# A change to a kernel

A Trainium2 kernel in Tile for eight cores. Each change is traced through the code before it is run; then its result is given, and at the end why.

## The inputs

From the reference program:

~~~python
D_MODEL = 1024
BATCH = 1
SEQ = 1024
DEPTH = 2
N_MIXERS = 2
RMS_EPS = 1e-6
LN_EPS = 1e-5
GMLP_EXPAND = 2
GMLP_WIDTH = GMLP_EXPAND * D_MODEL
GMLP_CHUNK = 128
GMLP_GROUPS = 8
GMLP_GROUP_WIDTH = GMLP_WIDTH // GMLP_GROUPS
HEAD_DIM = 64
HEADS_PER_GROUP = D_MODEL // HEAD_DIM
DILATED_GROUPS = ((128, 1), (512, 4), (2048, 16))
N_DIL_GROUPS = len(DILATED_GROUPS)
ATTN_WIDTH = HEADS_PER_GROUP * HEAD_DIM
ATTN_BLOCK = 128
ROPE_THETA = 10000.0
N_A_LAYERS = (DEPTH + 1) // 2
N_B_LAYERS = DEPTH // 2
kernel_name = "hybrid_gmlp_dilated_attn_trunk"
_drawn_inputs = setup_float32
def setup_float32(seed: int = 0) -> dict:
    key = jax.random.key(0)
    ks = jax.random.split(key, 12)
    D = D_MODEL
    x = jax.random.normal(ks[0], (BATCH, SEQ, D), jnp.float32)
    norm_pre = 1.0 + 0.05 * jax.random.normal(ks[1], (DEPTH, D), jnp.float32)
    norm_post = 1.0 + 0.05 * jax.random.normal(ks[2], (DEPTH, D), jnp.float32)
    a_w_in = jax.random.normal(ks[3], (N_A_LAYERS, D, 3 * GMLP_WIDTH), jnp.float32) * D ** -0.5
    a_ln_g = 1.0 + 0.05 * jax.random.normal(ks[4], (N_A_LAYERS, GMLP_WIDTH), jnp.float32)
    a_ln_b = 0.02 * jax.random.normal(ks[5], (N_A_LAYERS, GMLP_WIDTH), jnp.float32)
    a_w_s = jax.random.normal(ks[6], (N_A_LAYERS, GMLP_GROUPS, GMLP_CHUNK, GMLP_CHUNK), jnp.float32) * GMLP_CHUNK ** -0.5
    a_b_s = 1.0 + 0.1 * jax.random.normal(ks[7], (N_A_LAYERS, GMLP_GROUPS, GMLP_CHUNK), jnp.float32)
    a_w_out = jax.random.normal(ks[8], (N_A_LAYERS, GMLP_WIDTH, D), jnp.float32) * GMLP_WIDTH ** -0.5
    b_w_in = jax.random.normal(ks[9], (N_B_LAYERS, D, N_DIL_GROUPS * 3 * ATTN_WIDTH + ATTN_WIDTH), jnp.float32) * D ** -0.5
    b_w_out = jax.random.normal(ks[10], (N_B_LAYERS, ATTN_WIDTH, D), jnp.float32) * ATTN_WIDTH ** -0.5
    return {"x": x, "norm_pre": norm_pre, "norm_post": norm_post,
            "a_w_in": a_w_in, "a_ln_g": a_ln_g, "a_ln_b": a_ln_b, "a_w_s": a_w_s,
            "a_b_s": a_b_s, "a_w_out": a_w_out, "b_w_in": b_w_in, "b_w_out": b_w_out}
def setup_float32(seed=0):
    import zlib
    import numpy as np
    out = dict(_drawn_inputs(seed))
    spreads = {}
    factors = {'a_ln_b': 5.168}
    for name, (base, spread) in spreads.items():
        noise = np.random.default_rng([zlib.crc32(name.encode()), seed]).standard_normal(out[name].shape)
        drawn = base * np.exp(spread * noise) if base else spread * noise
        out[name] = __import__('jax').numpy.asarray(drawn.astype(out[name].dtype))
    for name, factor in factors.items():
        out[name] = (out[name] * factor).astype(out[name].dtype)
    return out
def setup_inputs():
    return {k: jnp.asarray(v).astype(jnp.bfloat16) for k, v in setup_float32(0).items()}
~~~

## The kernel

This version passes the check below. Parts that the changes do not touch are left out, as marked.

~~~python
import numpy as np
import ml_dtypes
import concourse.bass as bass
from concourse import mybir
from concourse.replica_groups import get_cc_xor_peer_info
BF = mybir.dt.bfloat16
F32 = mybir.dt.float32
I32 = mybir.dt.int32
AF = mybir.ActivationFunctionType
OP = mybir.AluOpType
GROUPS = [list(range(8))]
D = 1024
S = 1024
BIG = 1e30
# ... lines 15 to 24 left out
def _tables():
    bf = ml_dtypes.bfloat16
    inv = (1.0 / (np.float32(10000.0) ** (np.arange(0, 64, 2, dtype=np.float32) / np.float32(64)))).astype(np.float32)
    ang = np.arange(S, dtype=np.float32)[:, None] * inv[None, :]
    cos = np.tile(np.cos(ang).T, (4, 1))
    sin = np.tile(np.sin(ang).T, (4, 1))
    rot = np.zeros((128, 128), np.float32)
    for h in range(2):
        for i in range(32):
            rot[h * 64 + 32 + i, h * 64 + i] = -1.0
            rot[h * 64 + i, h * 64 + 32 + i] = 1.0
    i = np.arange(128)[:, None]
    j = np.arange(128)[None, :]
    add = lambda ok: np.where(ok, 0.0, -BIG)
    cur, prev = j <= i, j >= i
    res = i % 4 == j % 4
    m01 = np.concatenate([add(prev), add(cur)], 1)
    m2 = np.concatenate([add(res), add(res & cur)], 1)
    small = np.concatenate([np.eye(128, dtype=np.float32), rot], 1).astype(bf)
    big = np.concatenate([cos, sin, m01, m2], 1).astype(bf)
    to_dil = (np.arange(32)[None, :] == i // 4).astype(np.float32)
# ... lines 46 to 52 stand in the diff
    out = outs[0]
    x = ins["x"]
    PE, ACT, DVE, POOL, SP = nc.tensor, nc.scalar, nc.vector, nc.gpsimd, nc.sync
    small_np, big_np, pair_np = _tables()
    smalld = nc.inline_tensor(small_np, name="ktabs")
    bigd = nc.inline_tensor(big_np, name="ktabb")
    paird = nc.inline_tensor(pair_np, name="ktabp")
    pid = nc.sync.partition_id()
    with tc.sbuf_pool(name="per", bufs=1) as per, tc.sbuf_pool(name="rot2", bufs=2) as r2, tc.psum_pool(name="ps", bufs=1) as psp:
        def bank(shape=(128, 512), dt=F32, tag="ps", nm="bk"):
            return psp.tile(list(shape), dt, name=nm, tag=tag, bufs=6 if tag == "ps" else 2)
# ... lines 64 to 70 stand in the diff
        wout = per.tile([128, 16, D], BF, name="wout")
        bw = per.tile([128, 8, 10, 128], BF, name="bw")
        bwo = per.tile([128, 8, D], BF, name="bwo")
        mhalf = per.tile([128, 8], F32, name="mhalf")
        POOL.memset(mhalf[:], -0.5)
        ones = per.tile([128, 128], BF, name="ones")
        POOL.memset(ones[:], 1.0)
        wide = per.tile([128, 512], BF, name="wide")
        POOL.memset(wide[:], 0.0)
# ... lines 80 to 85 stand in the diff
        s4 = [per.tile([128, 4], F32, name=f"s4{h}") for h in range(2)]
        h2T = [per.tile([128, 8, 8, 64], BF, name=f"h2T{h}") for h in range(2)]
        st = per.tile([128, 8, 6], F32, name="st")
        stall = [per.tile([128, 8, 4, 6], F32, name=f"stall{h}") for h in range(2)]
        yA = [per.tile([128, 8, 2, 64], BF, name=f"yA{h}") for h in range(2)]
        yR = [per.tile([128, 8, 2, 64], BF, name=f"yR{h}") for h in range(2)]
        h2s = [per.tile([128, 2, 4, 64], BF, name=f"h2s{h}") for h in range(2)]
        def rsqrt(pool, a, n, nm):
            y = pool.tile([128, n], F32, name="rq" + nm)
            POOL.tensor_tensor(y[:], a[:], mhalf[:, 0:n], OP.pow)
            return y
        class Exchange:
            def __init__(self, dst, pieces=1):
                self.dst = dst
                self.cm = tc.collective(replica_groups=GROUPS, shared_outs=[dst], sems=pieces)
                self.cc = self.cm.__enter__()
            def send(self, d_ap, s_ap, **kw):
                inc = self.cc.remote_dma_broadcast_einops(d_ap, s_ap, remote_sem=self.cc.sems[0], **kw)
                self.cc.wait_inc(self.cc.sems[0], inc, acquire=[self.dst])
                self.cm.__exit__(None, None, None)
            def send_pieces(self, d_aps, s_aps, **kw):
                incs = [self.cc.remote_dma_broadcast_einops(d, s, remote_sem=sem, **kw) for d, s, sem in zip(d_aps, s_aps, self.cc.sems)]
                for d, inc, sem in zip(d_aps, incs, self.cc.sems):
                    self.cc.wait_inc(sem, inc, acquire=[d])
                self.cm.__exit__(None, None, None)
        ms_cm = tc.manual_schedule(engines={mybir.EngineType.PE, mybir.EngineType.Activation, mybir.EngineType.DVE, mybir.EngineType.Pool})
        ms_cm.__enter__()
        pa_cm = tc.sbuf_pool(name="pa", bufs=1)
        pa = pa_cm.__enter__()
        pa2_cm = tc.sbuf_pool(name="pa2", bufs=2)
        pa2 = pa2_cm.__enter__()
        xn = pa.tile([128, 8, D], BF, name="xn")
        wv = pa.tile([128, 8, 256], BF, name="wv")
        wu = pa.tile([128, 8, 256], BF, name="wu")
        wz = pa.tile([128, 8, 256], BF, name="wz")
        g0 = pa.tile([128, 8], BF, name="g0")
        g0f = pa.tile([128, 8], F32, name="g0f")
        win = ins["a_w_in"]
        loads = []
        def load(dst, src):
            return SP.dma_start(dst, src)
        def big_load(dst, src):
            i = load(dst, src)
            if len(loads) >= LANES:
                tc.add_manual_dep(i.ins, loads[-LANES].ins.name, mybir.DependencyInfo(mybir.DependencyClass.Sync, mybir.DependencyReason.DATA), reason="few loads in flight")
            loads.append(i)
        def loadx(c):
            load(xn[:, c, :], x[0, c * 128:(c + 1) * 128, :])
        def loadw(t, off):
            load(t[:], win[0, :, bass.ds(pid * 256 + off, 256)].rearrange("(k p) n -> p k n", p=128))
        wsn = pa.tile([128, 128], BF, name="wsn")
        lng = pa.tile([128, 2], BF, name="lng")
        lnb = pa.tile([128, 2], BF, name="lnb")
        bsB = pa.tile([128, 128], BF, name="bsB")
        def halves(n):
            return slice(n * 64, n * 64 + 64), slice(n * 512, n * 512 + 512)
        smalls = []
        smalls.append(lambda: load(ptab[:], paird[:, :]))
        for n in range(2):
            ps_, cs = halves(n)
            smalls.append(lambda ps_=ps_, cs=cs: load(xo[0][ps_, :], x[0, bass.ds(pid * 64, 64), cs]))
            smalls.append(lambda ps_=ps_, cs=cs: load(gQ[ps_, :], ins["norm_pre"][1:2, cs].partition_broadcast(64)))
# ... lines 148 to 154 stand in the diff
            load(small[:], smalld[:, :])
            loadx(1)
            load(g0[:], ins["norm_pre"][0, :].rearrange("(k p) -> p k", p=128))
            loadx(2)
            loadw(wv, 2048)
            loadx(3)
            loadx(4)
            loadw(wz, 4096)
            loadx(5)
            loadx(6)
            loadx(7)
            load(wsn[:], ins["a_w_s"][0, 0, :, :])
            load(lng[:], ins["a_ln_g"][0, :].rearrange("(c p) -> p c", p=128))
            load(lnb[:], ins["a_ln_b"][0, :].rearrange("(c p) -> p c", p=128))
            loadw(wu, 0)
            load(bsB[:], ins["a_b_s"][0, 0:1, :].partition_broadcast(128))
        wo3 = ins["a_w_out"][0].rearrange("(k p) n -> p k n", p=128)
        for k in range(16):
            big_load(wout[:, k, :], wo3[:, k, :])
            if k % 2:
                smalls.pop(0)()
        bwin = ins["b_w_in"][0]
        JS = [0, 1, 3, 4, 6, 7, 2, 5, 8, 9]
        for j, src in enumerate(JS):
            for k in range(0, 8, 4):
                big_load(bw[:, k:k + 4, j, :], bwin[k * 128:k * 128 + 512, bass.ds(pid * 128 + src * 1024, 128)].rearrange("(k p) n -> p k n", p=128))
            if smalls:
                smalls.pop(0)()
            if j == 1:
                big_load(big[:, 0:1024], bigd[:, 0:1024])
# ... lines 185 to 190 stand in the diff
        hT = pa.tile([128, 8, S], BF, name="hT")
        vsb = pa.tile([128, 8, 256], BF, name="vsb")
        vh = pa.tile([128, 8, 256], BF, name="vh")
        DVE.tensor_copy(g0f[:], g0[:])
        def fold(t, ks, eng):
            for k in ks:
                if eng is ACT:
                    ACT.activation(t[:, k, :], t[:, k, :], AF.Copy, scale=g0f[:, k:k + 1])
                else:
                    DVE.tensor_scalar(t[:, k, :], t[:, k, :], g0f[:, k:k + 1], None, OP.mult)
        rs_of = {}
        def sq_x(c, eng):
            junk = pa2.tile([128, D], BF, name="junk")
            ss = pa2.tile([128, 1], F32, name="ss", bufs=4)
            rs = pa2.tile([128, 1], F32, name="rs", bufs=4)
            if eng is ACT:
                ACT.activation(junk[:], xn[:, c, :], AF.Square, accum_out=ss[:])
            else:
                DVE.scalar_tensor_tensor(junk[:], xn[:, c, :], 1.0, xn[:, c, :], OP.mult, OP.mult, accum_out=ss[:])
            POOL.tensor_scalar(rs[:], ss[:], 1.0 / D, 1e-6, OP.mult, OP.add)
            POOL.tensor_tensor(rs[:], rs[:], mhalf[:, 0:1], OP.pow)
            rs_of[c] = rs
        tps = {}
        def scale_x(c):
            DVE.tensor_scalar(xn[:, c, :], xn[:, c, :], rs_of[c][:], None, OP.mult)
        def tr_x(c):
            tps[c] = bank((128, 8, 128), BF, nm="tp")
# ... lines 218 to 221 left out
        def vpart(c):
            vp = bank((128, 256))
# ... lines 224 to 230 left out
        def proj_A(w, h, ct, mid=()):
# ... lines 232 to 238 left out
        def zpart(h, ct, later=None):
            zp = proj_A(wz, h, ct)
            zt = pa2.tile([128, 512], BF, name="zt")
# ... lines 242 to 247 left out
        def vnorm_stats(h):
# ... lines 249 to 252 left out
            DVE.tensor_scalar(ve[:], mv[:, :, 1], 1e-5, None, OP.add)
            vn[h] = mv, rsqrt(pa2, ve, 4, "v")
        def vnorm(h):
            mv, rsv = vn[h]
            nmr = pa2.tile([128, 4], F32, name="nmr")
            def one(c):
                DVE.tensor_scalar(vh[:, 4 * h + c, :], vsb[:, 4 * h + c, :], rsv[:, c:c + 1], nmr[:, c:c + 1], OP.mult, OP.add)
            return [lambda: DVE.scalar_tensor_tensor(nmr[:], mv[:, :, 0], -1.0, rsv[:], OP.mult, OP.mult)] + [lambda c=c: one(c) for c in range(4)]
        def spatial(h, ct, zz):
            sp = bank((128, 4, 128))
            for c in range(4):
                PE.matmul(sp[:, c, :], vh[:, 4 * h + c, ct * 128:(ct + 1) * 128], wsT[:], start=True, stop=True)
            sv = pa2.tile([128, 4, 128], BF, name="sv")
            DVE.scalar_tensor_tensor(sv[:], sp[:], hg[:, ct:ct + 1], t2[:, ct:ct + 1, :].to_broadcast([128, 4, 128]), OP.mult, OP.add)
            svz = pa2.tile([128, 512], BF, name=f"svz{ct}")
            DVE.tensor_tensor(svz[:], sv[:].rearrange("p c t -> p (c t)"), zz[:], OP.mult)
            return svz
        ugs = {}
        def upart(h, ct, svz, mid=()):
            up = proj_A(wu, h, ct, mid)
            ug = pa2.tile([128, 512], BF, name="ug")
            ACT.activation(ug[:], up[:], AF.Gelu)
            ugs[h, ct] = ug
            if svz is not None:
# ... lines 277 to 283 stand in the diff
                if kk == 5:
                    for f in mid:
                        f()
                for n in range(2):
                    PE.matmul(y2[n * 64:n * 64 + 64, :], yR[h][:, kk // 2, kk % 2, :], wout[:, kk, n * 512:(n + 1) * 512], start=(kk == 0), stop=(kk == 15))
            return y2
        def mid_norm(h, mid=(), fill=()):
            y2 = out_proj(h, mid)
            s3 = s4[h]
            yp = r2.tile([128, 512], BF, name="yp")
            DVE.tensor_tensor(yp[:], y2[:], gP[:], OP.mult)
            junkb = r2.tile([128, 512], BF, name="junk5")
            ACT.activation(junkb[:], yp[:], AF.Square, accum_out=s3[:, 2:3])
            junk = r2.tile([128, 512], BF, name="junk5")
            ACT.activation(junk[:], y2[:], AF.Square, accum_out=s3[:, 0:1])
            junkc = r2.tile([128, 512], BF, name="junk6")
            DVE.scalar_tensor_tensor(junkc[:], yp[:], 2.0, xo[h][:], OP.mult, OP.mult, accum_out=s3[:, 1:2])
            if h == 1:
                ex_h2[1] = Exchange(h2T[1][:], 2)
            yield
            pp = bank((128, 4), tag="oz", nm="pp")
            PE.matmul(pp[:], pair, s3[:], start=True, stop=True)
            c3 = r2.tile([128, 4], F32, name="c3")
            a = r2.tile([128, 1], F32, name="a0")
            DVE.tensor_scalar(a[:], pp[:, 0:1], 1.0 / D, 1e-6, OP.mult, OP.add)
            DVE.tensor_scalar(c3[:], pp[:], 1.0 / D, None, OP.mult)
            sx = r2.tile([128, 1], F32, name="sx")
            DVE.tensor_scalar(sx[:], pp[:, 3:4], 1.0 / D, 1e-6, OP.mult, OP.add)
            rs = rsqrt(r2, a, 1, "m")
            yq = r2.tile([128, 512], BF, name="yq")
            DVE.tensor_tensor(yq[:], yp[:], gQ[:], OP.mult)
            for _ in range(2):
                fill and fill.pop(0)()
            t = r2.tile([128, 1], F32, name="tm")
            DVE.tensor_scalar(t[:], c3[:, 2:3], rs[:], c3[:, 1:2], OP.mult, OP.add)
            v = r2.tile([128, 1], F32, name="vm")
            DVE.tensor_scalar(v[:], t[:], rs[:], sx[:], OP.mult, OP.add)
            rs2 = rsqrt(r2, v, 1, "n")
            for _ in range(2):
                fill and fill.pop(0)()
            r12 = r2.tile([128, 1], F32, name="r12")
            DVE.tensor_tensor(r12[:], rs[:], rs2[:], OP.mult)
            d1 = r2.tile([128, 128], BF, name="d1")
            d2 = r2.tile([128, 128], BF, name="d2")
            DVE.tensor_scalar(d2[:], ident, rs2[:], None, OP.mult)
            DVE.tensor_scalar(d1[:], ident, r12[:], None, OP.mult)
            yield
            tph = bank((128, 4, 2, 64), tag="oz", nm="tph")
            for dj in range(4):
                PE.matmul(tph[:, dj, :, :].rearrange("p n t -> p (n t)"), xq[h][:, dj * 128:dj * 128 + 128], d2[:], start=True, stop=False)
                PE.matmul(tph[:, dj, :, :].rearrange("p n t -> p (n t)"), yq[:, dj * 128:dj * 128 + 128], d1[:], start=False, stop=True)
            ACT.copy(h2s[h][:].rearrange("p n d t -> p d n t"), tph[:])
            ex_h2[h].send_pieces([h2T[h][:, 4 * n:4 * n + 4] for n in range(2)], [h2s[h][:, n] for n in range(2)], repeat="R p k t -> S p k R t")
# ... lines 337 to 342 stand in the diff
        ex_h2 = {}
        wsm = pa.tile([128, 128], BF, name="wsm")
        wsT = pa.tile([128, 128], BF, name="wsT")
        hbs = pa.tile([128, 128], F32, name="hbs")
        hg = pa.tile([128, 2], F32, name="hg")
        hb = pa.tile([128, 2], F32, name="hb")
        t2 = pa.tile([128, 2, 128], F32, name="t2")
        def spatial_weight():
            wsTp = bank((128, 128), BF, nm="wsTp")
            PE.transpose(wsTp[:], wsm[:], ident)
            DVE.tensor_copy(wsT[:], wsTp[:])
            DVE.tensor_scalar(hbs[:], bsB[:], 0.5, None, OP.mult)
            DVE.tensor_scalar(hg[:], lng[:], 0.5, None, OP.mult)
            DVE.tensor_scalar(hb[:], lnb[:], 0.5, None, OP.mult)
        def spatial_bias():
            rsp = bank((128, 128))
            PE.matmul(rsp[:], ones[:], wsT[:], start=True, stop=True)
            for ct in range(2):
                DVE.scalar_tensor_tensor(t2[:, ct, :], rsp[:], hb[:, ct:ct + 1], hbs[:], OP.mult, OP.add)
        def own_tokens(h):
            DVE.tensor_tensor(xq[h][:], xo[h][:], gQ[:], OP.mult)
            junk = r2.tile([128, 512], BF, name="junk5")
            ACT.activation(junk[:], xo[h][:], AF.Square, accum_out=s4[h][:, 3:4])
        warm = pa.tile([128, 1], F32, name="warm")
        ACT.activation(warm[:], mhalf[:, 0:1], AF.Gelu)
        ex = Exchange(stall[0][:])
        scratch = bank(nm="scratch")
        for _ in range(9):
# ... lines 371 to 418 left out
        ex = Exchange(yR[0][:])
# ... lines 420 to 443 left out
        ex = Exchange(stall[1][:])
        stats_send(ex, 1)
        own_tokens(0)
        m0 = mid_norm(0, (), fill := [])
        ex_h2[0] = Exchange(h2T[0][:], 2)
        vnorm_stats(1)
        next(m0)
        z10 = zpart(1, 0, zf := [])
        fill[:0] = vnorm(1) + zf
        next(m0)
        z11 = zpart(1, 1, zf)
        fill.append(zf[1])
        upart(1, 0, None, [lambda: next(m0)])
        svs = [spatial(1, 0, z10), spatial(1, 1, z11)]
        umul(1, 0, svs[0])
        upart(1, 1, svs[1])
        ex = Exchange(yR[1][:])
        a2a(ex, 1)
        pa2_cm.__exit__(None, None, None)
        pa_cm.__exit__(None, None, None)
        with tc.sbuf_pool(name="pb", bufs=1, reuse_waits="tile") as pb, tc.sbuf_pool(name="pb2", bufs=2, reuse_waits="tile") as pb2:
            qk = {(g, w): pb.tile([128, S], BF, name=f"qk{g}{w}") for g in range(3) for w in range(2)}
            V0 = pb.tile([128, 8, 128], BF, name="V0")
# ... lines 467 to 476 stand in the diff
            def P(hf, g, w, *mid):
                p = bank()
                for k in range(8):
# ... lines 480 to 486 stand in the diff
                ra = pb2.tile([128, 512], BF, name="ra")
                rb = pb2.tile([128, 512], BF, name="rb")
                ts_ = slice(hf * 512, hf * 512 + 512)
                DVE.tensor_tensor(rb[:], raw[:], sin[:, ts_], OP.mult)
                DVE.tensor_tensor(ra[:], raw[:], cos[:, ts_], OP.mult)
                roped[hf, g, w] = ra, rb
            def R(hf, g, w):
                ra, rb = roped[hf, g, w]
                rp = bank()
                PE.matmul(rp[:], rot, rb[:], start=True, stop=True)
                if g == 0:
                    DVE.tensor_tensor(qk[g, w][:, hf * 512:hf * 512 + 512], rp[:], ra[:], OP.add)
                else:
                    dv = qk[g, w][:].rearrange("p (r n i) -> p r n i", r=4, n=2)[:, :, hf, :]
                    DVE.tensor_tensor(dv, perm(rp[:]), perm(ra[:]), OP.add)
# ... lines 502 to 505 left out
            def scores(hf, g, e, mx, zs):
# ... lines 507 to 509 left out
                tl = [bank(nm="s0"), bank(nm="s1")]
                for i, (li, qb, hp) in enumerate(blks):
                    k0, nn = (qb * 128 - 128, 256) if hp else (qb * 128, 128)
                    for h in range(2):
                        hs = slice(h * 64, h * 64 + 64)
                        PE.matmul(tl[h][:, i * 256:i * 256 + nn], q[hs, qb * 128:qb * 128 + 128], kx[hs, k0:k0 + nn], start=(i == 0), stop=True, skip_group_check=True)
                sc = {}
                for i, (li, qb, hp) in enumerate(blks):
                    nn = 256 if hp else 128
                    for h in range(2):
                        sc[h, li] = pb2.tile([128, 256], F32, name="sc", bufs=8)
                        DVE.tensor_tensor_reduce(sc[h, li][:, 0:nn], tl[h][:, i * 256:i * 256 + nn], mk[:, 256 - nn:256], 1.0, NEGINF, OP.add, OP.max, accum_out=mx[:, h * 4 + li:h * 4 + li + 1])
                nm = pb2.tile([128, 2, 2], F32, name="nm", bufs=3)
# ... lines 523 to 546 left out
            def weights(MZ):
# ... lines 548 to 558 left out
                zt = pb2.tile([128, 8], F32, name="zj")
# ... lines 560 to 562 left out
                DVE.scalar_tensor_tensor(a[:], e[:], 0.5, zt[:].unsqueeze(1).to_broadcast([128, 3, 8]), OP.mult, OP.mult)
                yield a
            def to_tokens(a):
                ex_ = pb2.tile([128, 4, 4, 2], BF, name="ext")
                DVE.tensor_tensor(ex_[:], a[:, 0, :].rearrange("p (h r) -> p r h", h=2).unsqueeze(2).to_broadcast([128, 4, 4, 2]),
                                  is_blk.unsqueeze(1).unsqueeze(3).to_broadcast([128, 4, 4, 2]), OP.mult)
                def move():
                    bm = bank((128, 8), nm="bm")
                    for r in range(4):
                        PE.matmul(bm[:], to_tok[:, 3 - r:131 - r], ex_[:, r, :, :].rearrange("p b h -> p (b h)"), start=(r == 0), stop=(r == 3))
                    a0 = pb2.tile([128, 4, 2], F32, name="a0t")
                    DVE.tensor_copy(a0[:].rearrange("p b h -> p (b h)"), bm[:])
                    return a0
                return move
            def diagonals(hf, g, ag, eng=DVE):
                dg = {}
                for li, qb, hp in qblocks(hf, g):
                    for h in range(2):
                        dg[li, h] = pb2.tile([128, 128], BF, name="dg", bufs=24)
                        eng.tensor_scalar(dg[li, h][:], ident, ag(h, li), None, OP.mult)
                return dg
            def weighted_banks(hf, g, dg):
                units = [(li, qb, kb, 128 * (hp and kb == qb)) for li, qb, hp in qblocks(hf, g) for kb in ((qb - 1, qb) if hp else (qb,))]
                for u0 in range(0, len(units), 2):
                    us = units[u0:u0 + 2]
                    tp = bank((128, 2, 2, 128), nm="tw")
                    for u, (li, qb, kb, off) in enumerate(us):
# ... lines 590 to 609 stand in the diff
                for b in range(4):
                    if b == 2:
# ... lines 612 to 650 stand in the diff
                    if k == 4:
# ... lines 652 to 678 stand in the diff
                def Sc(g, e):
                    mx, zs = (S0[:, 0:8], S0[:, 8:16]) if g == 0 else (MZ[:, 0, g, :], MZ[:, 1, g, :])
                    return lambda: scores(hf, g, e, mx, zs)
                def Ro(g, w):
                    return lambda: R(hf, g, w)
                moves = []
                def dil():
                    moves.append(to_dilated(S0, MZ))
                def undil():
                    moves[0]()
                P(hf, 0, 0)
                t1()
                P(hf, 0, 1, Ro(0, 0))
                t2()
                P(hf, 1, 0, Ro(0, 1))
                t3()
                P(hf, 1, 1, Ro(1, 0), Sc(0, 0))
                t4()
                if hf == 0:
                    side = mid_norm(1, [exps, Ro(1, 1), Sc(0, 2)], [Sc(1, 2), exps])
                    next(side)
                    P(hf, 2, 0, Sc(1, 0))
                    next(side)
                    P(hf, 2, 1, Ro(2, 0))
                    v0proj(hf)
                    R(hf, 2, 1)
# ... lines 705 to 713 left out
                else:
# ... lines 715 to 723 left out
                    next(w)
                    v12proj(hf, 0)
                    next(side)
                v12proj(hf, 2)
                z = zproj(hf)
                next(z)
                a = next(w)
                move0 = to_tokens(a)
                d1 = diagonals(hf, 1, lambda h, li: a[:, 1, h * 4 + li:h * 4 + li + 1])
                d2 = diagonals(hf, 2, lambda h, li: a[:, 2, h * 4 + li:h * 4 + li + 1], POOL)
                return move0, d1, d2, z
            def tail(hf, move0, d1, d2, z):
                O = bank(tag="oz", nm="O")
                started = set()
                bks = []
                def run(g, dg):
                    for bk in weighted_banks(hf, g, dg):
                        bks.append(bk)
                        if len(bks) > 3 and len(bks) % 2 == 0:
                            for b in bks[-4:-2]:
                                add_values(O, b, started)
                        yield
                yield from run(1, d1)
                a0 = move0()
                d0 = diagonals(hf, 0, lambda h, li: a0[:, li, h:h + 1])
                yield from run(2, d2)
# ... lines 750 to 771 stand in the diff
~~~

## The check

Each version is built for the chip and then run in the instruction-level simulator with its race detector on. The run must end, and the outputs must be finite and agree with the reference within bounds. A version can fail by a data race, a semaphore race, a deadlock, NaN or inf, wrong values, a read of memory that it has not written, or a refusal by the build. The simulator fills memory that was never written with NaN and refuses most reads of bytes that still belong to an earlier tile. Tile gives a tile its slot at its first write; tiles of one tag take their slots in the order in which the code first writes them, while other ready work may be reordered; a deadlock over slots is found when the kernel is built.

## Change 1, to the kernel above

~~~diff
--- before.py
+++ after.py
@@ -46,7 +46,7 @@
     to_tok = (np.arange(131)[None, :] - 3 == 4 * (i % 32)).astype(np.float32)
     four = np.arange(4)[None, :]
     small = np.concatenate([small, to_tok.astype(bf)], 1)
-    pair = np.concatenate([i % 64 == j % 64, to_dil, i % 4 == four, i // 32 == four], 1).astype(np.float32)
+    pair = np.concatenate([i % 64 == j % 64, to_dil, i % 4 == four, i // 32 == four, i % 32 == j % 32], 1).astype(np.float32)
     return small, big, pair
 def kernel(tc, ins, outs):
     nc = tc.nc
@@ -64,7 +64,7 @@
         small = per.tile([128, small_np.shape[1]], BF, name="small")
         big = per.tile([128, big_np.shape[1]], BF, name="big")
         ptab = per.tile([128, pair_np.shape[1]], F32, name="ptab")
-        pair, to_dil, is_res, is_blk = (ptab[:, a:b] for a, b in ((0, 128), (128, 160), (160, 164), (164, 168)))
+        pair, to_dil, is_res, is_blk, quad = (ptab[:, a:b] for a, b in ((0, 128), (128, 160), (160, 164), (164, 168), (168, 296)))
         ident, rot, to_tok = small[:, 0:128], small[:, 128:256], small[:, 256:387]
         cos, sin = big[:, 0:1024], big[:, 1024:2048]
         m01, m2 = big[:, 2048:2304], big[:, 2304:2560]
@@ -80,6 +80,10 @@
         gP = per.tile([128, 512], BF, name="gP")
         gQ = per.tile([128, 512], BF, name="gQ")
         gF = per.tile([128, 512], BF, name="gF")
+        gF4 = per.tile([128, 256], BF, name="gF4")
+        x1q = [per.tile([128, 256], F32, name=f"x1q{q}") for q in range(2)]
+        eps = per.tile([128, 1], F32, name="eps")
+        POOL.memset(eps[:], 1e-6)
         xo = [per.tile([128, 512], BF, name=f"xo{h}") for h in range(2)]
         xq = [per.tile([128, 512], BF, name=f"xq{h}") for h in range(2)]
         x1 = [per.tile([128, 512], F32, name=f"x1{h}") for h in range(2)]
@@ -148,7 +152,8 @@
             smalls.append(lambda ps_=ps_, cs=cs: load(gP[ps_, :], ins["norm_post"][0:1, cs].partition_broadcast(64)))
         for n in range(2):
             ps_, cs = halves(n)
-            smalls.append(lambda ps_=ps_, cs=cs: load(xo[1][ps_, :], x[0, bass.ds(pid * 64 + 512, 64), cs]))
+            for q in range(2):
+                smalls.append(lambda n=n, q=q, cs=cs: load(xo[1][n * 64 + q * 32:n * 64 + q * 32 + 32, :], x[0, bass.ds(pid * 32 + 512 + 256 * q, 32), cs]))
             smalls.append(lambda ps_=ps_, cs=cs: load(gF[ps_, :], ins["norm_post"][1:2, cs].partition_broadcast(64)))
         with nc.allow_non_contiguous_dma(reason="small per-channel vectors"):
             loadx(0)
@@ -185,6 +190,10 @@
                 big_load(big[:, 1024:2048], bigd[:, 1024:2048])
             if j == 3:
                 load(big[:, 2048:2560], bigd[:, 2048:2560])
+        while smalls:
+            smalls.pop(0)()
+        for c in range(4):
+            load(gF4[c * 32:c * 32 + 32, :], ins["norm_post"][1:2, c * 256:c * 256 + 256].partition_broadcast(32))
         bo3 = ins["b_w_out"][0].rearrange("(k p) n -> p k n", p=128)
         for k in range(8):
             big_load(bwo[:, k, :], bo3[:, k, :])
@@ -277,7 +286,11 @@
                 umul(h, ct, svz)
         def umul(h, ct, svz):
             ug = ugs[h, ct]
-            DVE.tensor_tensor(yA[h][:, :, ct, :], ug[:].rearrange("p (s t) -> p s t", s=8), svz[:].rearrange("p (s t) -> p s t", s=8), OP.mult)
+            if h == 0:
+                DVE.tensor_tensor(yA[h][:, :, ct, :], ug[:].rearrange("p (s t) -> p s t", s=8), svz[:].rearrange("p (s t) -> p s t", s=8), OP.mult)
+            else:
+                a, b = (t[:].rearrange("p (q s t) -> p s q t", q=2, s=8) for t in (ug, svz))
+                DVE.tensor_tensor(yA[h][:, :, ct, :].rearrange("p s (q t) -> p s q t", q=2), a, b, OP.mult)
         def out_proj(h, mid=()):
             y2 = bank(tag="oz", nm="y2")
             for kk in range(16):
@@ -337,6 +350,11 @@
             while fill:
                 fill.pop(0)()
             DVE.scalar_tensor_tensor(x1[h][:], yp[:], rs[:], xo[h][:], OP.mult, OP.add)
+            if h == 1:
+                for q in range(2):
+                    for c in range(4):
+                        r0 = c // 2 * 64 + q * 32
+                        SP.dma_start(x1q[q][c * 32:c * 32 + 32, :], x1[1][r0:r0 + 32, c % 2 * 256:c % 2 * 256 + 256])
             yield
         def a2a(ex, h):
             ex.send(yR[h][:].rearrange("p r c t -> p r (c t)"), yA[h][:].rearrange("p r c t -> p r (c t)"), rearrange="R P S F -> S P R F")
@@ -467,10 +485,20 @@
             V12 = pb.tile([128, 8, 2, 128], BF, name="V12")
             zzb = [pb.tile([128, 512], BF, name=f"zzb{h}") for h in range(2)]
             yB = [pb.tile([128, 512], BF, name=f"yB{h}") for h in range(2)]
-            yR2 = [pb.tile([128, 8, 64], BF, name=f"yRb{h}") for h in range(2)]
-            xf = [wout[:, 4 * h:4 * h + 4, :].rearrange("p a (b f) -> p (a b) f", b=2) for h in range(2)]
+            yR2 = pb.tile([128, 8, 64], BF, name="yRb")
+            yRq = pb.tile([128, 2, 8, 32], BF, name="yRq")
+            xf = wout[:, 0:4, :].rearrange("p a (b f) -> p (a b) f", b=2)
+            xfq = wout[:, 4:8, :].rearrange("p a (b f) -> p (a b) f", b=4).rearrange("p (q r) f -> p q r f", q=2)
             def hk(h, k):
-                return h2T[h][:, k, :, :].rearrange("p r t -> p (r t)")
+                if h == 0:
+                    return h2T[h][:, k, :, :].rearrange("p r t -> p (r t)")
+                return h2T[h][:, k, :, :].rearrange("p r (q t) -> p q r t", q=2)
+            def hk_block(h, k, b):
+                return hk(h, k)[:, b * 128:b * 128 + 128] if h == 0 else hk(h, k)[:, b // 2, b % 2 * 4:b % 2 * 4 + 4, :]
+            def hk_res(h, k, r):
+                return hk(h, k)[:, r::4] if h == 0 else hk(h, k)[:, :, :, r::4]
+            def whole(h, p):
+                return p[:] if h == 0 else p[:].rearrange("p (q r t) -> p q r t", q=2, r=8)
             def perm(ap):
                 return ap.rearrange("p (i r) -> p r i", r=4)
             roped = {}
@@ -480,7 +508,7 @@
                     if k == 6:
                         for f in mid:
                             f()
-                    PE.matmul(p[:], bw[:, k, g * 2 + w, :], hk(hf, k), start=(k == 0), stop=(k == 7))
+                    PE.matmul(whole(hf, p), bw[:, k, g * 2 + w, :], hk(hf, k), start=(k == 0), stop=(k == 7))
                 raw = pb2.tile([128, 512], BF, name="raw")
                 ACT.copy(raw[:], p[:])
                 exps()
@@ -590,20 +618,25 @@
                         for h in range(2):
                             PE.matmul(tp[:, u, h, :], pts[hf, g, h, li][:, off:off + 128], dg[li, h][:], start=True, stop=True, skip_group_check=True)
                     n = len(us)
-                    pw = pb2.tile([128, 2, 2, 128], BF, name="pw", bufs=6)
+                    pw = pb2.tile([128, 2, 2, 128], BF, name="pw", bufs=12)
                     turn[0] ^= 1
                     (DVE.tensor_copy if turn[0] else ACT.copy)(pw[:, 0:n], tp[:, 0:n])
                     yield g, pw, us
             turn = [0]
-            def oview(t, hs, g, li):
-                return t[hs, li * 128:li * 128 + 128] if g == 0 else perm(t[hs, :])[:, li, :]
-            def add_values(O, bk, started):
+            def add_values(O, bk, started, q=None):
                 g, pw, us = bk
                 for u, (li, qb, kb, off) in enumerate(us):
                     for h in range(2):
                         hs = slice(h * 64, h * 64 + 64)
                         lv = V0[:, kb, hs] if g == 0 else V12[:, kb, g - 1, hs]
-                        PE.matmul(oview(O, hs, g, li), lv, pw[:, u, h, :], start=h not in started, stop=True, skip_group_check=True)
+                        if g == 0:
+                            c = li if q is None else li % 2
+                            dst, p = O[hs, c * 128:c * 128 + 128], pw[:, u, h, :]
+                        elif q is None:
+                            dst, p = perm(O[hs, :])[:, li, :], pw[:, u, h, :]
+                        else:
+                            dst, p = perm(O[hs, 0:256])[:, li, :], pw[:, u, h, q * 64:q * 64 + 64]
+                        PE.matmul(dst, lv, p, start=h not in started, stop=True, skip_group_check=True)
                         started.add(h)
             def v0proj(hf, *mid):
                 vp = bank((128, 512))
@@ -612,39 +645,60 @@
                         for f in mid:
                             f()
                     for k in range(8):
-                        PE.matmul(vp[:, b * 128:b * 128 + 128], hk(hf, k)[:, b * 128:b * 128 + 128], bw[:, k, 6, :], start=(k == 0 and b == 0), stop=(k == 7), skip_group_check=True)
+                        PE.matmul(vp[:, b * 128:b * 128 + 128], hk_block(hf, k, b), bw[:, k, 6, :], start=(k == 0 and b == 0), stop=(k == 7), skip_group_check=True)
                 ACT.copy(V0[:, 4 * hf:4 * hf + 4, :].rearrange("p b n -> p (b n)"), vp[:])
             def v12proj(hf, r0):
                 vp = bank((128, 2, 256))
                 for e in range(2):
                     for k in range(8):
-                        PE.matmul(vp[:, e, :], hk(hf, k)[:, r0 + e::4], bw[:, k, 7:9, :].rearrange("p j n -> p (j n)"), start=(k == 0 and e == 0), stop=(k == 7), skip_group_check=True)
+                        PE.matmul(vp[:, e, :], hk_res(hf, k, r0 + e), bw[:, k, 7:9, :].rearrange("p j n -> p (j n)"), start=(k == 0 and e == 0), stop=(k == 7), skip_group_check=True)
                 vdst = V12[:].rearrange("p (r n) g k -> p r n (g k)", n=2)[:, r0:r0 + 2, hf, :]
                 (DVE.tensor_copy if r0 == 0 else ACT.copy)(vdst, vp[:])
             def zproj(hf):
                 p = bank(tag="oz", nm="zb")
                 for k in range(8):
-                    PE.matmul(p[:], bw[:, k, 9, :], hk(hf, k), start=(k == 0), stop=(k == 7))
-                zt = pb2.tile([128, 512], BF, name="ztb")
+                    PE.matmul(whole(hf, p), bw[:, k, 9, :], hk(hf, k), start=(k == 0), stop=(k == 7))
+                zt = pb2.tile([128, 512], BF, name="ztb", bufs=1)
                 yield
                 ACT.activation(zt[:], p[:], AF.Tanh, scale=0.5)
                 yield
                 DVE.scalar_tensor_tensor(zzb[hf][:], zt[:], 1.0, p[:], OP.add, OP.mult)
                 yield
-            def store(hf):
-                ov = out[0].rearrange("(h r t) f -> h t r f", h=2, t=64)
-                for n in range(2):
-                    SP.dma_start(ov[hf][:, :, n * 512:(n + 1) * 512], xf[hf][n * 64:n * 64 + 64, :, :])
-            def gather0(ex, slots, src):
-                cc, sem = ex.cc, ex.cc.sems[0]
+            def gather0(ex, srcs):
+                cc = ex.cc
                 for arm in tc.SwitchCoreId([mybir.EngineType.Pool], n=128):
                     r = arm.logical % 8
                     to = get_cc_xor_peer_info(arm.logical, r)
-                    cc.remote_dma(slots[:, r, :], src[:], remote_sem=sem, pid=to.peer_pid, routing_id=to.peer_routing_id, dma_engine_mask=to.peer_dma_mask)
+                    for q in range(2):
+                        cc.remote_dma(xfq[:, q, r, :], srcs[q][:], remote_sem=cc.sems[q], pid=to.peer_pid, routing_id=to.peer_routing_id, dma_engine_mask=to.peer_dma_mask)
                     if r == 0:
-                        inc = sum(get_cc_xor_peer_info(arm.logical + q, q).peer_dma_mask.bit_count() for q in range(8))
-                        cc.wait_inc(sem, inc, acquire=[slots])
+                        inc = sum(get_cc_xor_peer_info(arm.logical + p, p).peer_dma_mask.bit_count() for p in range(8))
+                        for q in range(2):
+                            cc.wait_inc(cc.sems[q], inc, acquire=[xfq[:, q]])
                 ex.cm.__exit__(None, None, None)
+                ov = out[0].rearrange("(h r t) f -> h t r f", h=4, t=32)
+                for q in range(2):
+                    for c in range(4):
+                        (SP, ACT)[c % 2].dma_start(ov[2 + q][:, :, c * 256:c * 256 + 256], xfq[c * 32:c * 32 + 32, q])
+            def finish_quarter(q):
+                o2 = bank((128, 256), tag="oz", nm="o2q")
+                for k in range(8):
+                    for c in range(4):
+                        PE.matmul(o2[c * 32:c * 32 + 32, :], yRq[:, q, k, :], bwo[:, k, c * 256:c * 256 + 256], start=(k == 0), stop=(k == 7), tile_position=(0, 32 * c))
+                yield
+                ss = pb2.tile([128, 1], F32, name="ssq")
+                junk = pb2.tile([128, 256], BF, name="junkq", bufs=1)
+                ACT.activation(junk[:], o2[:], AF.Square, accum_out=ss[:])
+                og = pb2.tile([128, 256], F32, name="ogq")
+                DVE.tensor_tensor(og[:], o2[:], gF4[:], OP.mult)
+                pp = bank((128, 4), tag="oz", nm="ppq")
+                PE.matmul(pp[:, 0:1], quad, ss[:], start=True, stop=True)
+                rs = pb2.tile([128, 2], F32, name="rsq")
+                ACT.activation(rs[:, 0:1], pp[:, 0:1], AF.Ln, bias=eps[:], scale=1.0 / D)
+                ACT.activation(rs[:, 1:2], rs[:, 0:1], AF.Exp, scale=-0.5)
+                x2 = pb2.tile([128, 256], BF, name="x2q")
+                DVE.scalar_tensor_tensor(x2[:], og[:], rs[:, 1:2], x1q[q][:], OP.mult, OP.add)
+                yield x2
             def finish(hf, mid=(), fill=()):
                 o2 = bank(tag="oz", nm="o2")
                 for k in range(8):
@@ -652,27 +706,28 @@
                         for f in mid:
                             f()
                     for n in range(2):
-                        PE.matmul(o2[n * 64:n * 64 + 64, :], yR2[hf][:, k, :], bwo[:, k, n * 512:(n + 1) * 512], start=(k == 0), stop=(k == 7))
+                        PE.matmul(o2[n * 64:n * 64 + 64, :], yR2[:, k, :], bwo[:, k, n * 512:(n + 1) * 512], start=(k == 0), stop=(k == 7))
                 ss = pb2.tile([128, 1], F32, name="ssb")
-                junk = pb2.tile([128, 512], BF, name="junkb")
+                junk = pb2.tile([128, 512], BF, name="junkb", bufs=1)
                 ACT.activation(junk[:], o2[:], AF.Square, accum_out=ss[:])
-                ex = Exchange(xf[hf])
+                ex = Exchange(xf)
                 yield
                 pp = bank((128, 4), tag="oz", nm="ppb")
                 PE.matmul(pp[:, 0:1], pair, ss[:], start=True, stop=True)
                 a = pb2.tile([128, 1], F32, name="ab")
                 DVE.tensor_scalar(a[:], pp[:, 0:1], 1.0 / D, 1e-6, OP.mult, OP.add)
-                og = pb2.tile([128, 512], F32, name="og")
+                og = pb2.tile([128, 512], F32, name="og", bufs=1)
                 DVE.tensor_tensor(og[:], o2[:], gF[:], OP.mult)
                 rs = rsqrt(pb2, a, 1, "b")
                 for f in fill:
                     f()
-                x2 = pb2.tile([128, 512], BF, name="x2")
+                x2 = pb2.tile([128, 512], BF, name="x2", bufs=1)
                 DVE.scalar_tensor_tensor(x2[:], og[:], rs[:], x1[hf][:], OP.mult, OP.add)
-                if hf == 0:
-                    ex.send(xf[hf], x2[:], repeat="R p f -> S p R f")
-                    store(hf)
-                yield ex, x2
+                ex.send(xf, x2[:], repeat="R p f -> S p R f")
+                ov = out[0].rearrange("(h r t) f -> h t r f", h=2, t=64)
+                for n in range(2):
+                    SP.dma_start(ov[0][:, :, n * 512:(n + 1) * 512], xf[n * 64:n * 64 + 64, :, :])
+                yield
             def front(hf, t1, t2, t3, t4):
                 S0 = pb2.tile([128, 16], F32, name="S0")
                 MZ = pb2.tile([128, 2, 3, 8], F32, name="MZ")
@@ -750,22 +805,60 @@
                 next(z)
                 next(z)
                 yield from run(0, d0)
-                ex = Exchange(yR2[hf][:])
+                ex = Exchange(yR2[:])
                 for bk in bks[-2:]:
                     add_values(O, bk, started)
                 DVE.tensor_tensor(yB[hf][:], O[:], zzb[hf][:], OP.mult)
-                ex.send(yR2[hf][:], yB[hf][:].rearrange("p (s t) -> p s t", s=8), rearrange="R P S F -> S P R F")
+                ex.send(yR2[:], yB[hf][:].rearrange("p (s t) -> p s t", s=8), rearrange="R P S F -> S P R F")
             none = lambda: None
+            def tail_quarters(move0, d1, d2, z):
+                bks = []
+                Oq = [bank(tag="oz", nm="Oq")]
+                started = set()
+                def run(gen, n=4):
+                    for _, bk in zip(range(n), gen):
+                        bks.append(bk)
+                        if len(bks) > 3 and len(bks) % 2 == 0:
+                            for b in bks[-4:-2]:
+                                add_values(Oq[0], b, started, 0)
+                run(weighted_banks(1, 1, d1))
+                a0 = move0()
+                d0 = diagonals(1, 0, lambda h, li: a0[:, li, h:h + 1])
+                run(weighted_banks(1, 2, d2))
+                next(z)
+                next(z)
+                g0 = weighted_banks(1, 0, d0)
+                run(g0, 2)
+                ex = Exchange(yRq[:], 2)
+                late = [bk for _, bk in zip(range(2), g0)]
+                for b in bks[-2:]:
+                    add_values(Oq[0], b, started, 0)
+                def send(q):
+                    c = slice(q * 256, q * 256 + 256)
+                    DVE.tensor_tensor(yB[1][:, c], Oq[q][:, 0:256], zzb[1][:, c], OP.mult)
+                    inc = ex.cc.remote_dma_broadcast_einops(yRq[:, q], yB[1][:, c].rearrange("p (s t) -> p s t", s=8), remote_sem=ex.cc.sems[q], rearrange="R P S F -> S P R F")
+                    ex.cc.wait_inc(ex.cc.sems[q], inc, acquire=[yRq[:, q]])
+                send(0)
+                Oq.append(bank(tag="oz", nm="Oq"))
+                started = set()
+                for b in bks[:8] + late:
+                    add_values(Oq[1], b, started, 1)
+                send(1)
+                ex.cm.__exit__(None, None, None)
+                ex = Exchange(xfq, 2)
+                warm = pb2.tile([128, 1], F32, name="warmb", bufs=1)
+                ACT.activation(warm[:], eps[:], AF.Ln)
+                f = [finish_quarter(q) for q in range(2)]
+                next(f[0])
+                scratch = bank(nm="scratch")
+                for _ in range(3):
+                    PE.matmul(scratch[:], ones[:], wide[:], start=True, stop=True)
+                x2 = [next(f[0])]
+                next(f[1])
+                x2.append(next(f[1]))
+                ms_cm.__exit__(None, None, None)
+                gather0(ex, x2)
             tl0 = tail(0, *front(0, none, lambda: own_tokens(1), none, none))
             def some(n):
                 return lambda: [next(tl0, None) for _ in range(n)]
-            tl1 = tail(1, *front(1, some(3), some(3), some(3), some(4)))
-            for _ in tl1:
-                pass
-            scratch = bank(nm="scratch")
-            for _ in range(8):
-                PE.matmul(scratch[:], ones[:], wide[:], start=True, stop=True)
-            *_, (ex, x2) = finish(1)
-            ms_cm.__exit__(None, None, None)
-            gather0(ex, xf[1], x2)
-            store(1)
+            tail_quarters(*front(1, some(3), some(3), some(3), some(4)))
~~~

### Trace

1. Hunks, in order.
- `_tables`: `pair` gains a 128-column block `i % 32 == j % 32`; `ptab` becomes 296 columns, with `quad` at 168:296.
- `per` gains `gF4` (512 B), `x1q` (2 x 1024 B) and `eps`.
- `xo[1]` loads become four of 32 rows; `smalls` is drained; `gF4` gets four loads.
- `umul` permutes tokens for h = 1; `mid_norm(1)` gains eight SP copies into `x1q`.
- `yR2` is single, `yRq` is [128,2,8,32], `xf` and `xfq` are views of `wout`; `hk` is changed for half 1, and `hk_block`, `hk_res` and `whole` are new.
- `pw` goes to 12 buffers; `ztb`, `junkb`, `og` and `x2` go to 1; `add_values` takes q.
- `gather0` has two semaphores and eight stores; `finish_quarter` is new; `finish` serves half 0 only.
- `tail_quarters` replaces the second `tail` and `finish(1)`; its banks use tag `oz` (2) and `ps` (6).

2. Table and loads. 128+32+4+4 = 168, plus 128 = 296, so `quad` covers exactly the new block and `ptab` is loaded whole. `smalls` holds 1 + 6 + (2 x 2 + 2) = 13 entries, given the one `gP` load per n. The `wout` loop pops 8 unguarded, the j loop pops the other 5, and `while smalls` would catch any remainder. The lambdas bind n, q and cs by default argument. `xo[1]` row n*64+q*32+t gets token 512+256q+32·pid+t, column half n. All 128 rows are covered: 0:32, 32:64, 64:96, 96:128.

3. Does the first half of the network produce the same token order? `ug` has columns (q s t) with 2·8·32 = 512, and `yA[1][:, s, ct, (q t)]` receives them as s, q, t. Core s therefore gets tokens q·256+s·32+t in slot q·32+t. `out_proj` puts these in rows n·64+q·32+t, which are the rows of `xo[1]`. The DVE operands have three free dimensions each, with equal counts 8, 2, 32. Order matches; closed by the `xo[1]` load.

4. `x1q[q]` row c·32+t reads `x1[1]` row (c//2)·64+q·32+t, columns (c%2)·256. For c = 0: rows q·32, columns 0:256. For c = 3: rows 64+q·32, columns 256:512, which are model columns 768:1024. Right. The copies follow the DVE write of `x1[h]` and precede the generator's last yield, as that write did, and Tile sees both accesses.

5. `hk(1,k)` gives [128,2,8,32] in q, r, t order; steps are 32, 64, 1. `whole(1,p)` has the same counts, so column q·256+r·32+t holds token q·256+r·32+t, natural order. RoPE and `zzb` thus index correctly. `hk_block` for b = 3 takes q = 1, r = 4:8: tokens 256+128..511, block 3. `hk_res` takes t = r::4; 32 is a multiple of 4, so the residue is that of the whole token and the 2·8·8 = 128 entries ascend.

6. Are these legal as a TensorE operand? The stationary of `v12proj` has three free dimensions. The Trainium skill's SBUF page gives an operand as one start address with step and count pairs in a 4-D layout, partitions coming from dim 0. Dim 0 here steps one row and three later steps fit. The multi-dimensional shape test in the builder is not printed, so some doubt remains there; the hardware form does not refuse it.

7. Bank counts in `tail_quarters`. The body of `qblocks` is left out; for half 1 the printed key layouts (previous half at n = 0) imply four blocks with a previous one each, so 8 units and 4 banks per group. `zip(range(n), gen)` asks range first, so no extra bank is pulled and lost. `run` gets 4, then 4, then 2; `late` gets the last 2: 12 `pw` tiles, all held until Oq[1] is done. With 6 buffers the seventh held tile would have had no slot; `bufs=12` covers exactly 12, and the older half-0 tiles were consumed earlier on PE.

8. Quarter 0 additions: at length 4 banks 0,1; at 6 banks 2,3; at 8 banks 4,5; at 10 banks 6,7; then `bks[-2:]` is 8,9. Each bank is added once. Quarter 1 adds `bks[:8]` (g = 1 and 2) and `late` (g = 0, li = 2,3 to columns li%2). For dilated groups token = 4i+li, so i in q·64:q·64+64 lies in 256·q..256·q+255; `perm(O[hs, 0:256])` has 64 columns per li and the moving operand 64. Equal.

9. Does one `start` per h suffice? It clears the bank on the two quadrants of `hs`; later first writes of other columns find clear bits and overwrite, second units add. Oq[1] uses another bank with a fresh `started`. Only columns 0:256 are read in `send`, and g = 0 writes both 128-column parts of them. No unwritten PSUM is read.

10. `oz` slots, two: zb, Oq0, Oq1, o2q0, ppq0, o2q1, ppq1. Both `next(z)` calls, tanh then the DVE product, stand before Oq1's first write, so zb is free. o2q0 takes Oq0's slot after `send(0)`'s DVE read, ppq0 takes Oq1's after `send(1)`'s. o2q1 waits for `og` of q = 0 and the Square, both written earlier; ppq1 waits for Ln. Every release precedes its taker in the written order: no cycle.

11. Exchange on `yRq`. Piece q uses `sems[q]`, destination `yRq[:, q]`, counts 8 x 32 against yB's 256 columns. Could the wait for piece 0, issued before piece 1's send, hang? Each core sends its piece 0 before waiting, and piece 0 needs nothing of piece 1. Separate semaphores mean no increment can meet the other wait. A peer's write of piece 1 touches bytes other than the `yRq[:, 0]` that PE reads. The `yB[1]` columns 256:512 are disjoint from the source of piece 0.

12. `finish_quarter`: K = 128, M = 32, outputs at partitions 0, 32, 64, 96 with `tile_position=(0, 32 * c)`. The tensor engine page says the column tile follows the output's start partition, so these agree. Each c has its own quadrant, so `start` at k = 0 clears only that quadrant's bits; four interleaved groups do not disturb one another. ACT and DVE both read o2; Tile orders same-bank accesses by two engines.

13. Norm: `quad` sums rows equal mod 32, hence the four 256-column parts of one token. Ln(ss/1024+1e-6) then Exp(-0.5·) is the reciprocal root. `eps` is set by `POOL.memset` early, and `gF4` row c·32 holds columns c·256. Ln of 1e-6 in `warm` is finite. The product uses `x1q[q]` in the same layout.

14. `gather0`: each core sends to core 0, slot [q, r], on `sems[q]`; core 0 waits the same total on each, acquiring `xfq[:, q]`. Each semaphore gets one send per core, so the count is right. `xfq` is [128,2,8,256] in `wout` rows 4:8, disjoint from `xf`. Other cores store old `wout` bytes, which were loaded. `ov[2+q]` with h = 4 maps to token 512+256q+32r+t. The eight stores cover every column of the second half, by SP and ACT, both DMA issuers.

15. `finish(0)` keeps two yields and sends before the last one, so its callers' `next` counts hold. Single buffers are enough, since `x2`, `og` and `junkb` are now written once; `ztb` twice, the second after the first is read.

16. Space: the printed growth is about 3 KiB in `per` and in the later pools +6144 for `pw`, about +3.6 KiB for the quarter tiles, -5 KiB from halved buffers. The total cannot be formed, as tiles such as `pts` are left out.

17. Weighing: token order, slots, counts and semaphores all close. The riskiest new access is the read of `yRq[:, q]`, closed by `wait_inc(..., acquire=[yRq[:, q]])`. Remaining doubts are a builder refusal of a multi-dimensional stationary operand or of space. The forecast is a pass.

Verdict before the run: it passes the check (chance of passing: 77 in 100).

### Result

The version was refused by the build.

~~~text
AssertionError: matmul: the stationary operand (lhsT) lowers to [[4096, 128], [64, 4], [1, 32]], which must be a [K, M] pattern with exactly one free dimension (got 3 dims including the partition dim); slice or rearrange lhsT so its free dims merge (the compiler back end: "RHS AP can only have one free dimension")
~~~

## Trying a fix

Step 6 reached this very operand but cleared it by the four-dimensional hardware form. `hk_block` for half 1 is `[64, 4], [1, 32]`, and TensorE's stationary side takes one free dimension; `hk_res` has three. `h2T[1]` must therefore arrive already in q, r, t order.

~~~diff
--- before.py
+++ after.py
@@ -347,5 +347,10 @@
                 PE.matmul(tph[:, dj, :, :].rearrange("p n t -> p (n t)"), yq[:, dj * 128:dj * 128 + 128], d1[:], start=False, stop=True)
             ACT.copy(h2s[h][:].rearrange("p n d t -> p d n t"), tph[:])
-            ex_h2[h].send_pieces([h2T[h][:, 4 * n:4 * n + 4] for n in range(2)], [h2s[h][:, n] for n in range(2)], repeat="R p k t -> S p k R t")
+            dsts = [h2T[h][:, 4 * n:4 * n + 4] for n in range(2)]
+            srcs = [h2s[h][:, n] for n in range(2)]
+            if h == 1:
+                dsts = [d.rearrange("p k r t -> p (k r t)").rearrange("p (m r t) -> p m r t", r=8, t=32) for d in dsts]
+                srcs = [s.rearrange("p k (q t) -> p (k q) t", q=2) for s in srcs]
+            ex_h2[h].send_pieces(dsts, srcs, repeat="R p k t -> S p k R t")
             while fill:
                 fill.pop(0)()
@@ -491,13 +496,11 @@
             xfq = wout[:, 4:8, :].rearrange("p a (b f) -> p (a b) f", b=4).rearrange("p (q r) f -> p q r f", q=2)
             def hk(h, k):
-                if h == 0:
-                    return h2T[h][:, k, :, :].rearrange("p r t -> p (r t)")
-                return h2T[h][:, k, :, :].rearrange("p r (q t) -> p q r t", q=2)
+                return h2T[h][:, k, :, :].rearrange("p r t -> p (r t)")
             def hk_block(h, k, b):
-                return hk(h, k)[:, b * 128:b * 128 + 128] if h == 0 else hk(h, k)[:, b // 2, b % 2 * 4:b % 2 * 4 + 4, :]
+                return hk(h, k)[:, b * 128:b * 128 + 128]
             def hk_res(h, k, r):
-                return hk(h, k)[:, r::4] if h == 0 else hk(h, k)[:, :, :, r::4]
+                return hk(h, k)[:, r::4]
             def whole(h, p):
-                return p[:] if h == 0 else p[:].rearrange("p (q r t) -> p q r t", q=2, r=8)
+                return p[:]
             def perm(ap):
                 return ap.rearrange("p (i r) -> p r i", r=4)
~~~

Each k row of `h2T[1]` becomes 2 x 8 x 32 tokens in natural order, so blocks and residues are single runs or single strides. The pieces keep their bytes, rank, semaphores and counts; source and destination merge k with q into 8 rows of 32. New risks are the 64-byte runs, which double the descriptors of this send, and later refusals the first one hid, above all SBUF space and the tiled matmuls in `finish_quarter`. A pass is more likely than not. Chance of passing: 64 in 100.

The patched version was refused by the build.

~~~text
ValueError: Not enough space for pool "pb2" with 60.5 kb per partition, max_allocated=0 in MemoryType.SB. There was 56.84375 kb per partition left
Pool allocated at kernel.py:487
~~~

### A second try, on top of the first

The stationary refusal is gone; a fault it hid now shows. Pool "pb2" asks for 60.5 kb per partition and 56.84375 kb are left, so 3.65625 kb, 3744 bytes, are missing. Step 16 noted growth but formed no total. The change raises `pw` from 6 to 12 buffers: a [128, 2, 2, 128] bf16 tile is 1024 bytes a partition, so 6144 bytes more. Twelve banks are held until `Oq[1]` is summed, so returning to 6 would starve the second quarter. A repair must find room elsewhere. `wout` holds 16 rows of 2048 bytes; `xf` and `xfq` take rows 0:8, and rows 8:16 have no printed use after `out_proj(1)`, which precedes every `weighted_banks` call. They hold sixteen 1024-byte slots of the same dtype, which removes all 12288 bytes of `pw` from "pb2".

~~~diff
--- before.py
+++ after.py
@@ -622,9 +622,11 @@
                             PE.matmul(tp[:, u, h, :], pts[hf, g, h, li][:, off:off + 128], dg[li, h][:], start=True, stop=True, skip_group_check=True)
                     n = len(us)
-                    pw = pb2.tile([128, 2, 2, 128], BF, name="pw", bufs=12)
+                    slot = turn[1] % 16
+                    turn[1] += 1
+                    pw = wout[:, 8 + slot // 2, slot % 2 * 512:slot % 2 * 512 + 512].rearrange("p (u h t) -> p u h t", u=2, h=2)
                     turn[0] ^= 1
                     (DVE.tensor_copy if turn[0] else ACT.copy)(pw[:, 0:n], tp[:, 0:n])
                     yield g, pw, us
-            turn = [0]
+            turn = [0, 0]
             def add_values(O, bk, started, q=None):
                 g, pw, us = bk
~~~

"pb2" falls to 48.5 kb against 56.84375 kb. The counter gives half 1's twelve held banks distinct slots out of sixteen, and a reused slot's earlier reads on TensorE stand before the new write in program order, where Tile makes the write wait. The slots are disjoint from both gather destinations. Remaining risks are a left-out use of rows 8:16 and faults still hidden in `finish_quarter`, the regrouped send or the two-piece exchanges. Chance of passing: 70 in 100.

The patched version passed the check.

The run confirms both repairs under the check; the patched version was not run on a chip. They cure the faults and keep the quarters; the price is shorter runs in the send of `h2T[1]` and no separate storage for `pw`. The first patch was built without the second and got as far as the space refusal; the second was not tried without the first. "Step 6 reached this very operand" is false: it looked at `v12proj`, while the message fits `hk_block`. "Twelve banks are held until `Oq[1]` is summed" is false too: `bks[8]` and `bks[9]` end with `Oq[0]`.

## Why change 1 failed

The deciding rule comes from the message: the free dimensions of a stationary operand must merge into one. The Trainium skill's SBUF page describes a general operand layout, and the message is narrower for this operand. In the first passing kernel r and t of `h2T[h]` merged into one run of 512, so a block was a plain slice and a residue one stride.

The second rule is space: a pool needs, for each tag, its buffers times its largest tile, and must fit in what the open pools leave. Before the change `pw` took 6 buffers, and the quarter tiles, `x1q` and `gF4` did not exist.

On a chip. The build refuses this version, so no program exists and nothing reaches a chip.

The trace in hindsight. Step 6 went wrong. It raised the right question and closed it with "Dim 0 here steps one row and three later steps fit." It looked only at `v12proj`, not at `hk_block` in `v0proj`, which step 5 had checked for token order alone. The printed code showed the change: every earlier lhsT slice of `hk` had one free dimension. Step 17 did name both a refusal of the stationary operand and space as remaining doubts, and both came true, one behind the other. Step 16 listed the growth but could form no total.

Step 7 is also inaccurate: not all twelve `pw` tiles are held until `Oq[1]` is done. `bks[8]` and `bks[9]` end with `Oq[0]`. Twelve are still written before those two are read, so its count stands. Step 11 treated `wait_inc` as holding the core. It holds no core by itself, and piece 1's send does not touch the acquired `yRq[:, 0]`, so the feared hang could not arise, and the conclusion survives for another reason.

The patched version lets the exchange deliver `h2T[1]` in q, r, t order and keeps the `pw` tiles in rows 8:16 of `wout`.

To carry over. When a change reorders tokens by a view of an SBUF tile instead of by its layout, write out the step and count pairs of each slice used as a matmul's lhsT and check that its free dimensions merge into one. When a change adds tiles or buffers, and the total cannot be formed from the printed code, count space as an open risk and look for memory whose last use has passed.
